# A change to a kernel

A Trainium2 kernel in raw Bass. Each change is traced through the code before it is run; then its result is given, and at the end why.

## The inputs

From the reference program:

~~~python
D_MODEL = 1024
BATCH = 1
SEQ = 512
DEPTH = 1
PLE_DIM = 256
MIX_WIDTH = D_MODEL
ATTN_WIDTH = MIX_WIDTH // 2
CONV_WIDTH = MIX_WIDTH - ATTN_WIDTH
V_DIM = 64
NOPE_DIM = 64
ROPE_DIM = 32
N_ATTN_HEADS = ATTN_WIDTH // V_DIM
Q_RANK = D_MODEL // 4
KV_RANK = D_MODEL // 4
N_CONV_GROUPS = 8
CONV_K = 3
IN_COLS = Q_RANK + KV_RANK + ROPE_DIM + 3 * CONV_WIDTH
D_FF = ((8 * D_MODEL // 3 + 255) // 256) * 256
ROPE_THETA = 10000.0
Q_BLOCK = 128
EPS = 1e-6
DEPTH_2 = 2
CHUNK = 64
N_MIXERS = 2
RET_HEADS = 4
RET_DK = D_MODEL // RET_HEADS
RET_DV = 2 * RET_DK
RET_QK = RET_HEADS * RET_DK
RET_VW = RET_HEADS * RET_DV
ROPE_BASE = 10000.0
ATT_HEADS = 16
ATT_DH = D_MODEL // ATT_HEADS
PAST_CHUNKS = 8
BAND_PAST = PAST_CHUNKS * CHUNK
BAND = (PAST_CHUNKS + 1) * CHUNK
MAX_REL = 256
REL_TABLE = MAX_REL + CHUNK
D_FF_2 = 4 * D_MODEL
_drawn_inputs = setup_inputs
def setup_inputs(seed=0):
    out = dict(first_inputs(seed))
    for name, value in second_inputs(seed + 1).items():
        if name != "x":
            out[name + "_2"] = value
    return out
def setup_inputs(seed=0):
    import zlib
    import numpy as np
    out = dict(_drawn_inputs(seed))
    spreads = {}
    factors = {'ple_norm': 3.065,
     'mix_norm_g_2': 4.024,
     'ret_gn_g_2': 8.0,
     'att_rel_bias_2': 8.0,
     'mlp_norm_g_2': 3.259}
    for name, (base, spread) in spreads.items():
        noise = np.random.default_rng([zlib.crc32(name.encode()), seed]).standard_normal(out[name].shape)
        drawn = base * np.exp(spread * noise) if base else spread * noise
        out[name] = __import__('jax').numpy.asarray(drawn.astype(out[name].dtype))
    for name, factor in factors.items():
        out[name] = (out[name] * factor).astype(out[name].dtype)
    return out
~~~

## The kernel

This version passes the check below. Parts that the changes do not touch are left out, as marked.

~~~python
from contextlib import ExitStack
import concourse.bass as bass
from concourse import mybir
F32 = mybir.dt.float32
F32R = mybir.dt.float32r
I32 = mybir.dt.int32
ALU = mybir.AluOpType
ACT = mybir.ActivationFunctionType
P = 128
S = 512
D = 1024
KD = D // P
CH = 2048
# ... lines 14 to 37 left out
MLP_GROUPS = 4
# ... lines 39 to 48 left out
class Phase:
    def __init__(self, prev, groups, iters=1):
        self.chunks, self.groups, self.iters = len(groups), sum(groups), iters
        self.upto = [sum(groups[:j]) for j in range(len(groups) + 1)]
        self.prev = prev
        if prev is None:
            self.chunk0, self.group0, self.pair0 = 0, 0, (0, 0)
        else:
            self.chunk0 = prev.chunk0 + prev.chunks * prev.iters
            self.group0 = prev.group0 + prev.groups * prev.iters
            self.pair0 = tuple(prev.pair0[p] + prev.pair[p] * prev.iters for p in (0, 1))
        self.odd = self.group0 % 2
        self.pair = tuple((self.groups + (p == self.odd)) // 2 for p in (0, 1))
        assert iters == 1 or self.chunks % 2 == 0
    def chunk(self, j, i=0):
        return Chunk(self, j, i)
    def group(self, pos, i=0):
        return Group(self, pos, i)
class Chunk:
    def __init__(self, ph, j, i):
        self.slot = (ph.chunk0 + j) % 2
        self.number = ph.chunk0 + j + i * ph.chunks
        self.loads = ((ph.chunk0 + j) // 2 + 1) * 16 + i * (ph.chunks // 2 * 16)
        self.early = isinstance(self.number, int) and self.number < 2
        if j >= 2:
            self.two_before = ph.group0 + i * ph.groups + ph.upto[j - 1]
        elif j == 1 and not self.early:
            self.two_before = ph.group0 + i * ph.groups
        elif not self.early:
            p = ph.prev
            self.two_before = ph.group0 - (p.upto[-1] - p.upto[-2])
class Group:
    def __init__(self, ph, pos, i):
        self.pair = (pos + ph.odd) % 2
        self.done = ph.group0 + pos + 1 + i * ph.groups
        self.empty = (ph.pair0[self.pair] + pos // 2) * 2 + i * (2 * ph.pair[self.pair])
        self.virgin = isinstance(self.empty, int) and self.empty == 0
    def bank(self, m):
        return 2 * self.pair + m
    def freed(self, m):
        return self.empty + m + 1
MIX = Phase(None, [1] * 3)
UKV = Phase(MIX, [4])
UQ = Phase(UKV, [4])
CONVS = Phase(UQ, [1] * 5)
WOUT = Phase(CONVS, [1] * 4)
PROJ = Phase(WOUT, [4])
FFN = Phase(PROJ, [1] * 12, 2)
FFN_LAST = Phase(FFN, [1] * 10)
GATE = Phase(FFN_LAST, [1] * 4)
RET = Phase(GATE, [1, 1, 1, 1, 1, 1, 2, 2], RH)
MLP_A = Phase(RET, [1] * 8, MLP_GROUPS)
ATT_ORDER = [(kind, g) for kind, g in zip("qkvqkvqkvqkvoooo", (0, 0, 0, 1, 1, 1, 2, 2, 2, 3, 3, 3, 0, 1, 2, 3))]
ATT = Phase(MLP_A, [4 if kind == "o" else 1 for kind, _ in ATT_ORDER])
ONE_PAIRS = H1 // 2
ONE_QUARTERS = 4 * CONVS.chunks
ONE_EVERY = 5
ATT_PAIRS = H2 // 2
BIAS_AFTER = (6, 8, 9, 11, 12, 14)
ATT_QUARTERS = 4 * (len(ATT_ORDER) - 2)
ATT_FIRST, ATT_EVERY = 3, 6
def pair_at(quarter):
# ... lines 111 to 118 stand in the diff
        self.n, self.split, self.halves = n, split, halves
        self.added = n + 1 if halves else n - 1
        self.index = prev.index + 1 if prev else 0
        self.sq0 = prev.sq0 + prev.n if prev else 0
        self.acc0 = prev.acc0 + prev.added if prev else 0
        self.out0 = prev.out0 + prev.split if prev else 0
N_MIX = Norm(None, 8, 8)
N_Q = Norm(N_MIX, 2, 2)
N_KV = Norm(N_Q, 2, 2)
N_CONVG = Norm(N_KV, 4, 4)
N_ATTG = Norm(N_CONVG, 4, 4)
N_POST = Norm(N_ATTG, 8, 0)
N_FFN = Norm(N_POST, 8, 8)
N_PLE = Norm(N_FFN, 8, 0, halves=True)
N_FPOST = Norm(N_PLE, 8, 0)
N_RET = Norm(N_FPOST, 8, 8, halves=True)
N_MLPA = Norm(N_RET, 8, 8, halves=True)
N_ATT = Norm(N_MLPA, 8, 8, halves=True)
N_MLPB = Norm(N_ATT, 8, 8, halves=True)
N_FINAL = Norm(N_MLPB, 8, 0)
SEMAPHORES = """first_in0 first_in1 first_in2 first_in3 first_hi rows_in pos_in ident_in kr_in ext_in ext_out bias_in0
 bias_in1 bias_in2 bias_in3 decay_in ret_tab_in krep_done out_done raw_ready0 raw_ready1 w_hi_ready w_lo_ready group_done
 pair_free0 pair_free1 memset_done gains_t gains_ready x_t x_copied p_t p_hi p_lo
 norm_sq norm_acc norm_stat norm_ln norm_r col_stat col_ln col_r norm_tmp norm_hi norm_lo
 angle sin_done table kr_hi kr_lo kr_done krope krope_hi krope_lo
 conv_ur conv_tap conv conv_out0 conv_out1 conv_read conv_inv att_weighed w_part kv_hi q_rope qr_hi qr_lo q_nope_hi r_squared ext_built mask_set
 pair_s pair_mx pair_nmx pair_exp pair_rs pair_p pair_t pair_hi pair_lo pair_pv pair_shift pair_o
 post_x o_zero ffn_hi ffn_lo ple_x ple_xhi ple_xlo ple_n ple_e
 ret_part ret_tmp ret_qk_hi ret_qk_lo ret_v ret_v_hi ret_s ret_sd ret_s_hi ret_s_lo ret_pv ret_o
# ... lines 148 to 154 stand in the diff
        def sb(name, shape, dt=F32):
            return ctx.enter_context(nc.sbuf_tensor(name, shape, dt))
        s = {name: ctx.enter_context(nc.semaphore(name)) for name in SEMAPHORES}
        raw_ready = [s["raw_ready0"], s["raw_ready1"]]
        pair_free = [s["pair_free0"], s["pair_free1"]]
        x = sb("x", [P, KD, S])
        o_at = nc.sbuf_base
        o_buf = sb("o_buf", [P, 8, S])
        probs_t = nc.alloc_sbuf_tensor_at("probs_t", (P, 8, S), F32R, offset=o_at)
        hn_hi = sb("hn_hi", [P, KD, S], F32R)
        hn_lo = sb("hn_lo", [P, KD, S], F32R)
        hid_at = nc.sbuf_base
        hid_hi = sb("hid_hi", [P, 16, S], F32R)
        hid_lo = sb("hid_lo", [P, 16, S], F32R)
        e_buf = nc.alloc_sbuf_tensor_at("e_buf", (P, KD, S), F32, offset=hid_at + 8 * S * 4)
        normed_x = nc.alloc_sbuf_tensor_at("normed_x", (P, KD, S), F32, offset=hid_at + 24 * S * 4)
        r_squared_t = nc.alloc_sbuf_tensor_at("r_squared_t", (P, S), F32, offset=hid_at + 27 * S * 4)
        raw = sb("raw", [P, 2, CH])
        w_hi = sb("w_hi", [P, 2, CH], F32R)
        w_lo = sb("w_lo", [P, 2, CH], F32R)
        scr_at = nc.sbuf_base
        scr = sb("scr", [P, 6, S])
        tab = sb("tab", [P, 2, S])
        aux_at = nc.sbuf_base
        aux = sb("aux", [P, 4, S])
        ident = sb("ident", [P, P])
        ones_r = sb("ones_r", [P, P], F32R)
        ones = ones_r[:, :].bitcast(F32)
        sq_halves = nc.alloc_sbuf_tensor_at("sq_halves", (P, 2, S), F32R, offset=scr_at + S * 4)
        aux_halves = nc.alloc_sbuf_tensor_at("aux_halves", (P, 2, S), F32R, offset=aux_at)
        gains = sb("gains", [P, N_GAINS])
        ext_at = nc.sbuf_base
        ext = sb("ext", [H2, EXT])
        att_tmp1 = nc.alloc_sbuf_tensor_at("att_tmp1", (P, S), F32, offset=ext_at)
        freq = sb("freq", [P, 2])
        eps = sb("eps", [P, 1])
        small = sb("small", [P, 5, 8])
        gain_pair = sb("gain_pair", [P, 2])
        rstd = sb("rstd", [P, S])
        ps = ctx.enter_context(nc.psum_tensor("ps", [P, 8, S], F32))
        ssq, sq, tmp, r_bc = scr[:, 0, :], scr[:, 1:3, :], scr[:, 3:5, :], scr[:, 5, :]
        sflat = scr[:, :, :].rearrange("p a b -> p (a b)")
        mx, nmx, sm, rs, r_col = (small[:, n, :] for n in range(5))
        def gain(name, t):
            at = GAIN_AT[name] + t
            return gains[:, at:at + 1]
        block = ctx.enter_context(nc.Block())
        def gain_rows(name):
            lead = " ".join("abc"[:len(T[name].shape) - 1])
            return T[name].rearrange(f"{lead} (t p) -> ({lead} t) p", p=P)
        def ukv_parts():
            slot = UKV.chunk0 % 2
            src = raw[:, slot, :].rearrange("p (k h t c) -> p k t h c", k=2, h=H1, t=2)
            hi_, lo_ = (ap[:, slot, :].rearrange("p (k t h c) -> p k t h c", k=2, t=2, h=H1) for ap in (w_hi, w_lo))
# ... lines 209 to 211 left out
        def uq_parts():
            slot = UQ.chunk0 % 2
            for k in range(2):
                src = raw[:, slot, k * 768:k * 768 + 768].rearrange("p (h c) -> p h c", h=H1)
                def to(start, width):
                    return [ap[:, slot, k * 1024 + start:k * 1024 + start + H1 * width]
                            .rearrange("p (h c) -> p h c", h=H1) for ap in (w_lo, w_hi)]
# ... lines 219 to 351 left out
        def _(sp):
            def load(c, src, k):
                if not c.early:
                    sp.wait_ge(s["w_lo_ready"], c.number - 1)
                cols = src.shape[-1]
                dst = raw[:, c.slot, 0:k * cols].rearrange("p (k c) -> p k c", k=k)
                sp.dma_start(dst, src).then_inc(raw_ready[c.slot], 16)
# ... lines 359 to 361 left out
            first_w = raw[:, 0, :].rearrange("p (k c) -> p k c", k=KD)
            for n in range(4):
                ks, at = slice(2 * n, 2 * n + 2), slice(256 * n, 256 * n + 256)
                sp.dma_start(xt[:, :, at], x_rows[:, :, at]).then_inc(s[f"first_in{n}"], 16)
                sp.dma_start(first_w[:, ks, :], w_in[:, ks, 0:256])\
                    .then_inc(raw_ready[0] if n == 3 else s[f"first_in{n}"], 16)
# ... lines 368 to 440 left out
            load_mlp(MLP_A, 0)
# ... lines 442 to 461 left out
            load_mlp(MLP_B, 1)
            for t in range(4):
                sp.wait_ge(s["fin_left"], t + 1)
                sp.wait_ge(s["fin_right"], t + 1)
# ... lines 466 to 468 left out
        def _(pool):
# ... lines 470 to 478 left out
            pool.wait_ge(raw_ready[1], MIX.chunk(1).loads)
# ... lines 480 to 483 left out
            def lo(number, slot, parts=False, quarters=4):
                pool.wait_ge(s["w_hi_ready"], number + 1)
                for n in range(quarters):
                    at = slice(n * 512, n * 512 + 512)
                    ins = pool.tensor_tensor(w_lo[:, slot, at], raw[:, slot, at], w_hi[:, slot, at].bitcast(F32),
                                             ALU.subtract)
                    if parts and n < 3:
                        ins.then_inc(s["w_part"], 1)
                ins.then_inc(s["w_lo_ready"], 1)
            pool.wait_ge(s["w_lo_ready"], 2)
            lo(MIX.chunk0 + 2, (MIX.chunk0 + 2) % 2)
            pool.wait_ge(s["w_lo_ready"], UQ.chunk0)
            pool.wait_ge(s["w_hi_ready"], UQ.chunk0 + 1)
            for w_lo_part, w_hi_part, raw_part in uq_parts():
                ins = pool.tensor_tensor(w_lo_part, raw_part, w_hi_part.bitcast(F32), ALU.subtract)
            ins.then_inc(s["w_lo_ready"], 1)
            def conv_scaled(half):
                xv = CONV_X[half]
                for m in range(2):
                    pool.wait_ge(pair_free[xv.pair], xv.freed(m))
                    if half == 0 and m == 0:
                        pool.wait_ge(s["r_squared"], 1)
                    u = conv_u[2 * half + m]
                    pool.tensor_tensor(u, u, r_squared, ALU.mult).then_inc(s["conv_ur"], 1)
            for n in range(CONVS.chunks):
                if n == 2:
                    conv_scaled(0)
                lo(CONVS.chunk0 + n, (CONVS.chunk0 + n) % 2)
                if n == 3:
                    conv_scaled(1)
            lo(WOUT.chunk0, WOUT.chunk0 % 2)
            for m in range(2):
                pool.wait_ge(pair_free[CONV_B[0].pair], CONV_B[0].freed(m))
                pool.tensor_tensor(conv_u[m], conv_u[m], rstd[:, :], ALU.mult).then_inc(s["conv_out0"], 1)
            lo(WOUT.chunk0 + 1, (WOUT.chunk0 + 1) % 2)
            lo(WOUT.chunk0 + 2, WOUT.chunk0 % 2, parts=True)
            lo(WOUT.chunk0 + 3, (WOUT.chunk0 + 1) % 2)
            lo(PROJ.chunk0, PROJ.chunk0 % 2)
            for n in range(3):
                lo(FFN.chunk0 + n, (FFN.chunk0 + n) % 2, parts=n == 2)
            first = FFN.chunk0 + 3
            before = (FFN_LAST.chunk0 + 6 - first) // 2
            with pool.Fori(0, before) as i:
                lo(first + 2 * i, first % 2)
                lo(first + 1 + 2 * i, (first + 1) % 2)
            for c in range(first + 2 * before, GATE.chunk0 + 4):
                lo(c, c % 2, parts=c == GATE.chunk0 + 2, quarters=3 if 6 <= c - FFN_LAST.chunk0 < 10 else 4)
            lo(RET.chunk0, RET.chunk0 % 2)
            pool.wait_ge(s["w_lo_ready"], RET.chunk0 + 2)
            def lo_run(first, end):
                after = (end - first) // 2
                with pool.Fori(0, after) as i:
                    lo(first + 2 * i, first % 2)
# ... lines 537 to 561 stand in the diff
                pe.wait_ge(s["w_lo_ready"], c.number + 1)
            def parts_ready(c, earlier):
                def wait(k):
                    if k == 6:
                        chunk_ready(c)
                    elif k % 2 == 0:
                        pe.wait_ge(s["w_part"], earlier + k // 2 + 1)
                return wait
            def three(o, hi, lo, rhs_hi, rhs_lo, start, stop):
                pe.matmul(o, hi, rhs_hi, start=start, stop=False, skip_group_check=True)
                pe.matmul(o, hi, rhs_lo, start=False, stop=False, skip_group_check=True)
                return pe.matmul(o, lo, rhs_hi, start=False, stop=stop, skip_group_check=True)
            def group_empty(g):
                if not g.virgin:
                    pe.wait_ge(pair_free[g.pair], g.empty)
            def product(c, g, kt, cols, m0, act_hi, act_lo, act_wait=None, ks=None, start=True, stop=True):
                hi = w_hi[:, c.slot, 0:kt * cols].rearrange("p (k c) -> p k c", k=kt)
                lo = w_lo[:, c.slot, 0:kt * cols].rearrange("p (k c) -> p k c", k=kt)
                ks = ks or range(kt)
                if start:
                    group_empty(g)
                for k in ks:
                    if act_wait is not None:
                        act_wait(k)
                    for m in range(2):
                        at = slice((m0 + m) * P, (m0 + m) * P + P)
                        ins = three(ps[:, g.bank(m), :], hi[:, k, at], lo[:, k, at],
                                    act_hi[:, k, :], act_lo[:, k, :], start and k == ks[0], stop and k == ks[-1])
                if stop:
                    ins.then_inc(s["group_done"], 1)
                return ins
            def normed(norm):
                return lambda k: pe.wait_ge(s["norm_lo"], norm.out0 + k + 1)
            def stat(norm, total=ssq):
                pe.wait_ge(s["norm_acc"], norm.acc0 + norm.n - 1)
                if norm.index:
                    pe.wait_ge(s["norm_ln"], norm.index)
                pe.matmul(ps[:, 7, :], ones[:, :], total, start=True, stop=True).then_inc(s["norm_stat"], 1)
            def stat_halves(norm, half, halves=sq_halves):
                pe.wait_ge(s["norm_acc"], norm.acc0 + norm.n + half)
                if half == 0:
                    pe.wait_ge(s["norm_ln"], norm.index)
                ins = pe.matmul(ps[:, 7, :], ones_r[:, :], halves[:, half, :],
                                start=half == 0, stop=half == 1, skip_group_check=True)
                if half:
                    ins.then_inc(s["norm_stat"], 1)
            def stat_columns(norm):
                pe.wait_ge(s["norm_acc"], norm.acc0 + norm.n - 1)
                for t in range(4):
# ... lines 611 to 662 left out
            hi = w_hi[:, c.slot, :].rearrange("p (k t c) -> p k t c", k=2, t=2)
            lo = w_lo[:, c.slot, :].rearrange("p (k t c) -> p k t c", k=2, t=2)
            pe.wait_ge(s["norm_lo"], N_KV.out0 + 2)
            for n in range(2):
# ... lines 667 to 673 left out
                ins.then_inc(s["group_done"], 1)
            for n in range(2):
# ... lines 676 to 682 left out
                ins.then_inc(s["group_done"], 1)
            c = UQ.chunk(0)
            chunk_ready(c)
            hi = w_hi[:, c.slot, :].rearrange("p (k c) -> p k c", k=2)
            lo = w_lo[:, c.slot, :].rearrange("p (k c) -> p k c", k=2)
            pe.wait_ge(s["norm_lo"], N_Q.out0 + 2)
            for n, tiles in enumerate(((4, 6), (5, 7), (0, 1), (2, 3))):
# ... lines 690 to 696 left out
                ins.then_inc(s["group_done"], 1)
            def pair_scores(a, tiles):
                p = a.p
                for t in tiles:
                    if t == 1 and tiles is ALL_TILES:
# ... lines 702 to 827 left out
            def ffn_first():
# ... lines 829 to 832 left out
                hi, lo = (ap[:, c.slot, :].rearrange("p (k c) -> p k c", k=KD) for ap in (w_hi, w_lo))
# ... lines 834 to 845 left out
            def ffn(ph, i, g_hid, kt, first=False):
                for j in range(kt // 2):
# ... lines 848 to 850 left out
                    for n in range(2):
# ... lines 852 to 856 left out
                        if ph is FFN and not first and j == 0 and n == 0:
# ... lines 858 to 877 left out
            hi, lo = (ap[:, c.slot, :].rearrange("p (k c) -> p k c", k=KD) for ap in (w_hi, w_lo))
# ... lines 879 to 896 left out
            def values_half(h, half):
                c = RET.chunk(2 + half, h)
                chunk_ready(c)
                hi, lo = (ap[:, c.slot, :].rearrange("p (k c) -> p k c", k=4) for ap in (w_hi, w_lo))
# ... lines 901 to 909 left out
                ins.then_inc(s["group_done"], 1)
# ... lines 911 to 971 left out
            def last_down(c, g):
                hi = w_hi[:, c.slot, :].rearrange("p (k c) -> p k c", k=KD)
                lo = w_lo[:, c.slot, :].rearrange("p (k c) -> p k c", k=KD)
                group_empty(g)
                for m in range(2):
# ... lines 977 to 980 left out
                    ins.then_inc(s["fin_half"] if m == 0 else s["group_done"], 1)
            def mlp(ph, norm, base, to_end=False):
                def body(i, first=False, last=False):
# ... lines 984 to 988 left out
                    for m in range(4):
# ... lines 990 to 992 left out
                        else:
                            product(ph.chunk(4 + m, i), ph.group(4 + m, i), 8, 256, 0, hid_hi, hid_lo,
                                    (lambda k: pe.wait_ge(s["mlp_lo"], base + i * 8 + k + 1)) if m == 0 else None)
# ... lines 996 to 1000 left out
            mlp(MLP_A, N_MLPA, 0)
            def token_quarter(c, g, t):
                hi = w_hi[:, c.slot, :].rearrange("p (k c) -> p k c", k=KD)
                lo = w_lo[:, c.slot, :].rearrange("p (k c) -> p k c", k=KD)
# ... lines 1005 to 1010 left out
                if t == 3:
                    ins.then_inc(s["group_done"], 1)
            def att_quarter(j, n):
# ... lines 1014 to 1019 left out
                elif kind == "o":
# ... lines 1021 to 1023 left out
                    hi, lo = (ap[:, c.slot, :].rearrange("p (k c) -> p k c", k=2) for ap in (w_hi, w_lo))
# ... lines 1025 to 1030 left out
                    ins.then_inc(s["group_done"], 1)
# ... lines 1032 to 1040 left out
            for quarter in range(ATT_QUARTERS):
                p, phase = pair_at(quarter)
                if 0 <= p < ATT_PAIRS:
                    a = PAIRS[p]
                    if phase == 0:
                        if a.half == 0:
                            pe.wait_ge(s["att_in_lo"], a.group * 4 + 4)
# ... lines 1048 to 1050 left out
                            pe.wait_ge(a.sem("mx"), 8 * a.nth + 2)
                        else:
                            pair_scores(a, LATE)
                    if phase == 3:
                        pair_transposes(a, 0)
                    if phase == 4:
                        if a.half == 0:
                            g = ATT.group(ATT.upto[ATT_ORDER.index(("v", a.group))])
                            pe.wait_ge(pair_free[g.pair], g.freed(1))
                        pair_values(a, 0)
                        pair_transposes(a, 1)
                    if phase == 5:
                        pair_values(a, 1)
                att_quarter(2 + quarter // 4, quarter % 4)
            mlp(MLP_B, N_MLPB, MLP_GROUPS * 8, to_end=True)
            def final_transposes(features, tokens):
                for f in features:
                    pe.wait_ge(s["fin_tmp"], f + 1)
                    for t in tokens:
                        ins = pe.transpose(final_ps(t, f), normed_x[:, f, t * P:(t + 1) * P], ident[:, :])
                ins.then_inc(s["fin_t"], 1)
            pe.wait_ge(s["norm_ln"], N_MLPB.index + 1)
            final_transposes(range(4), range(4))
            g = MLP_B.group(7, MLP_GROUPS - 1)
            pe.wait_ge(pair_free[g.pair], g.freed(1))
            g = MLP_B.group(6, MLP_GROUPS - 1)
            pe.wait_ge(pair_free[g.pair], g.freed(1))
            final_transposes((4,), range(4))
            pe.wait_ge(s["norm_acc"], N_FINAL.acc0 + KD - 1)
            for t in range(4):
                ins = pe.matmul(final_stat[:, t:t + 1], ssq[:, t * P:(t + 1) * P], ones[:, 0:1], start=True, stop=True,
                                skip_group_check=True)
            ins.then_inc(s["col_stat"], 1)
            final_transposes((5, 6, 7), range(2))
            final_transposes((5, 6, 7), (2,))
            pe.wait_ge(s["col_ln"], 3)
            final_transposes((5, 6, 7), (3,))
        @block.scalar
        def _(act):
            def split(c, columns=CH):
                act.wait_ge(raw_ready[c.slot], c.loads)
                if not c.early:
                    act.wait_ge(s["group_done"], c.two_before)
                act.activation(w_hi[:, c.slot, 0:columns], raw[:, c.slot, 0:columns], ACT.Copy)\
                    .then_inc(s["w_hi_ready"], 1)
            def split_negated(ph, c):
                act.wait_ge(raw_ready[c.slot], c.loads)
                act.wait_ge(s["group_done"], c.two_before)
                for half in range(2):
# ... lines 1100 to 1106 stand in the diff
                act.activation(dst, ps[:, g.bank(m), :], func).then_inc(pair_free[g.pair], 1)
            def square(norm, t, src, into=sq):
                if t == 0:
                    if norm.index:
                        act.wait_ge(s["norm_stat"], norm.index)
                    act.activation(ssq, src, ACT.Square).then_inc(s["norm_sq"], 1)
                else:
                    used = norm.acc0 + max(0, t - 2)
                    if used:
                        act.wait_ge(s["norm_acc"], used)
                    act.activation(into[:, t % 2, :], src, ACT.Square).then_inc(s["norm_sq"], 1)
            def rsqrt_columns(nth, dim, columns=ps[:, 6, 0:4]):
                act.wait_ge(s["col_stat"], nth + 1)
                act.activation(r_col[:, 0:4], columns, ACT.Ln, scale=1.0 / dim, bias=eps[:, 0:1])\
                    .then_inc(s["col_ln"], 1)
                act.wait_ge(s["col_ln"], nth + 1)
                act.activation(r_col[:, 0:4], r_col[:, 0:4], ACT.Exp, scale=-0.5).then_inc(s["col_r"], 1)
            def rsqrt(norm, dim, r=r_bc):
                act.wait_ge(s["norm_stat"], norm.index + 1)
                act.activation(r, ps[:, 7, :], ACT.Ln, scale=1.0 / dim, bias=eps[:, 0:1])\
                    .then_inc(s["norm_ln"], 1)
                act.wait_ge(s["norm_ln"], norm.index + 1)
                act.activation(r, r, ACT.Exp, scale=-0.5).then_inc(s["norm_r"], 1)
            def hi_tile(norm, t, dst):
                before = N_MIX.split + (N_CONVG.split if norm is N_ATTG else 0)
                act.wait_ge(s["norm_tmp"], norm.out0 - before + t + 1)
                act.activation(dst, tmp[:, t % 2, :], ACT.Copy).then_inc(s["norm_hi"], 1)
            def gained_hi(norm, t, at):
                act.activation(hn_hi[:, t, :], x[:, t, :], ACT.Copy, scale=gain(*at)).then_inc(s["norm_hi"], 1)
            def gained_x(norm, adding, name, row, ph):
                for t in range(KD):
                    g = adding[t // 2]
                    act.wait_ge(pair_free[g.pair], g.freed(t % 2))
                    gained_hi(norm, t, (name, row + t))
                    if t < 2:
                        square(norm, t, x[:, t, :])
                split_negated(ph, ph.chunk(1))
                for t in range(2, KD):
                    square(norm, t, x[:, t, :])
            n0 = GAIN_ROWS[0][1]
            act.dma_start(ident[:, :], T["c_ident"]).then_inc(s["ident_in"], 16)
            act.dma_start(aux[0:n0, 1, 0:P], gain_rows(GAIN_ROWS[0][0])).then_inc(s["ident_in"], 16)
            act.preload_act_table_set("natural_log_exp_and_others")
            act.wait_ge(s["gains_t"], 1)
            act.activation(gains[:, 0:n0], ps[:, 6, 0:n0], ACT.Copy).then_inc(s["gains_ready"], 1)
            act.wait_ge(s["gains_ready"], 1)
            def x_kept(f):
                act.wait_ge(s["norm_lo"], N_MIX.out0 + f + 1)
                act.activation(x[:, f, :], ps[:, 4 + f % 4, :], ACT.Copy).then_inc(s["x_copied"], 1)
# ... lines 1156 to 1158 left out
            def first_high(n):
                if n == 3:
                    act.wait_ge(raw_ready[0], MIX.chunk(0).loads)
# ... lines 1162 to 1164 left out
                act.activation(w_hi[:, 0, at], raw[:, 0, at], ACT.Copy)\
                    .then_inc(s["w_hi_ready" if n == 3 else "first_hi"], 1)
# ... lines 1167 to 1176 left out
            split(MIX.chunk(1))
# ... lines 1178 to 1186 left out
            split(MIX.chunk(2))
# ... lines 1188 to 1203 left out
            def split_parts(c, parts):
                act.wait_ge(raw_ready[c.slot], c.loads)
                act.wait_ge(s["group_done"], c.two_before)
                for _w_lo, w_hi_part, raw_part in parts:
                    ins = act.activation(w_hi_part, raw_part, ACT.Copy)
                ins.then_inc(s["w_hi_ready"], 1)
# ... lines 1210 to 1227 left out
            act.wait_ge(raw_ready[UQ.chunk(0).slot], UQ.chunk(0).loads)
# ... lines 1229 to 1233 left out
            ins.then_inc(s["w_hi_ready"], 1)
# ... lines 1235 to 1243 left out
            split(CONVS.chunk(0))
# ... lines 1245 to 1257 left out
            split(CONVS.chunk(1))
# ... lines 1259 to 1286 left out
            for quarter in range(ONE_QUARTERS + 1):
                p, phase = divmod(quarter - 1, ONE_EVERY)
                a = ONES[p]
                if quarter == ONE_QUARTERS:
                    act.wait_ge(s["conv_read"], 1)
                    conv_hi(0)
                    split(WOUT.chunk(1))
# ... lines 1294 to 1303 left out
                if quarter in (4, 8, 12, 16):
                    n = quarter // 4 + 1
                    split(CONVS.chunk(n) if n < CONVS.chunks else WOUT.chunk(0))
# ... lines 1307 to 1334 left out
            for m, following in enumerate((WOUT.chunk(2), WOUT.chunk(3), PROJ.chunk(0), None)):
                g = WOUT.group(m)
                group_ready(g)
                if following:
                    split(following)
# ... lines 1340 to 1353 left out
            split(FFN.chunk(0))
# ... lines 1355 to 1357 left out
            for n, t in enumerate(FFN_ORDER):
# ... lines 1359 to 1364 left out
                if n == 2:
                    split(FFN.chunk(1))
                    copy_e(3)
            for n, t in enumerate(FFN_ORDER):
                if n == 4:
                    split(FFN.chunk(2))
                if n >= 2:
                    square(N_FFN, n, x[:, t, :])
            split(FFN.chunk(3))
# ... lines 1374 to 1376 left out
            def gate_up(ph, i, g_hid, pairs, first=False):
                for j in range(pairs):
                    gate, up = ph.group(2 * j, i), ph.group(2 * j + 1, i)
                    if ph is FFN and j == 0:
# ... lines 1381 to 1388 left out
                    for m in range(2):
# ... lines 1390 to 1393 left out
                        act.activation(sq[:, m, :], sq[:, m, :], ACT.Silu).then_inc(s["ffn_silu"], 1)
                    columns = 6 * 256 if ph is FFN_LAST and j == pairs - 1 else CH
                    if j or not first:
                        split(ph.chunk(2 * j + 2, i), columns)
                    group_ready(up)
                    if j or not first:
                        split(ph.chunk(2 * j + 3, i), columns)
                    for m in range(2):
                        act.wait_ge(s["ffn_part"], g_hid + 2 * j + m + 1)
                        act.activation(hid_hi[:, 2 * j + m, :], tmp[:, m, :], ACT.Copy).then_inc(s["ffn_hi"], 1)
                    if ph is FFN:
                        for n in range(2):
                            spread_ext(8 * i + 2 * j + n)
            for i in range(2):
                gate_up(FFN, i, i * 8, 4, first=i == 0)
                for m in range(4):
                    split(FFN.chunk(10 + m, i))
# ... lines 1411 to 1415 left out
            for m in range(4):
                g = FFN_LAST.group(6 + m)
                group_ready(g)
                if m < 3:
                    split(FFN_LAST.chunk(8 + m), 6 * 256 if m < 2 else CH)
# ... lines 1421 to 1429 left out
            split(FFN_LAST.chunk(11))
            rsqrt(N_FPOST, D)
            for n, t in enumerate(GATE_ORDER):
# ... lines 1433 to 1436 left out
                if n == GATE_SPLIT + 2:
                    group_ready(GATE.group(0))
                    split(GATE.chunk(2))
# ... lines 1440 to 1444 left out
            split(GATE.chunk(3))
# ... lines 1446 to 1448 left out
            for m in range(1, 4):
                g = GATE.group(m)
                group_ready(g)
                if m == 2:
                    split(RET.chunk(0))
# ... lines 1454 to 1466 left out
            split(RET.chunk(1))
# ... lines 1468 to 1474 left out
            split(RET.chunk(2))
# ... lines 1476 to 1488 left out
            def head(h, first=False):
                if not first:
                    split(RET.chunk(1, h))
                for n in range(2):
# ... lines 1493 to 1496 left out
                    if n or not first:
                        split(RET.chunk(n + 2, h))
# ... lines 1499 to 1504 left out
                split(RET.chunk(4, h))
# ... lines 1506 to 1518 left out
                split(RET.chunk(5, h))
# ... lines 1520 to 1525 left out
                split(RET.chunk(6, h))
# ... lines 1527 to 1537 left out
                split(RET.chunk(7, h))
                act.preload_act_table_set("natural_log_exp_and_others")
                split(RET.chunk(8, h))
# ... lines 1541 to 1543 left out
            def mlp(ph, norm, base, next_norm, next_gain):
                def up(i, first=False):
                    for m in range(4):
# ... lines 1547 to 1551 left out
                        if m:
                            act.wait_ge(s["mlp_lo"], base + i * 8 + 2 * m)
                        for t in range(2):
                            act.wait_ge(pair_free[g.pair], g.freed(t))
                            act.activation(tmp[:, t, :], sq[:, t, :], ACT.Square).then_inc(s["mlp_sq"], 1)
                        for t in range(2):
                            act.wait_ge(s["mlp_sq"], base + i * 8 + 2 * m + t + 1)
                            act.activation(hid_hi[:, 2 * m + t, :], tmp[:, t, :], ACT.Copy)\
                                .then_inc(s["mlp_hi"], 1)
# ... lines 1561 to 1570 left out
                for m in range(4):
# ... lines 1572 to 1577 left out
                    if following and m == 2:
                        split(following)
# ... lines 1580 to 1584 left out
                    if following and m == 3:
                        split(following)
            gained_x(N_MLPA, [RET.group(n, RH - 1) for n in range(6, 10)], "mlp_norm_g_2", 0, MLP_A)
            mlp(MLP_A, N_MLPA, 0, N_ATT, ("mix_norm_g_2", 8))
            def take(j):
                kind, four = ATT_ORDER[j]
                g, slot = ATT.group(ATT.upto[j]), 8 * (four % 2)
                if kind == "v":
                    group_ready(g)
                    for t in range(4):
                        at = slice((t % 2) * 256, (t % 2) * 256 + 256)
                        act.activation(token_parts(four, t)[0], ps[:, g.bank(t // 2), at].rearrange("p (h c) -> p h c", h=4),
                                       ACT.Copy, scale=r_col[:, t:t + 1]).then_inc(s["att_in_hi"], 1)
                elif kind != "o":
                    for m in range(2):
                        act.wait_ge(pair_free[g.pair], g.freed(m))
                        act.activation(hid_hi[:, slot + 2 * "qk".index(kind) + m, :], att_tmp[m], ACT.Copy)\
                            .then_inc(s["att_in_hi"], 1)
# ... lines 1603 to 1605 left out
            split(ATT.chunk(2))
            take(0)
            group_ready(ATT.group(1))
            split(ATT.chunk(3))
            take(1)
            def pair_out_hi(p):
                if p == 5:
                    act.wait_ge(s["group_done"], ATT.group(ATT.upto[ATT_ORDER.index(("v", 3))]).done)
                act.wait_ge(s["pair_o"], 2 * PAIRS[p].nth + 2)
                act.activation(PAIRS[p].out(0), o_sum, ACT.Copy).then_inc(s["two_ohi"], 1)
            def next_split(quarter):
                j = 1 + quarter // 4
                group_ready(ATT.group(ATT.upto[j + 1] - 1))
                split(ATT.chunk(j + 2) if j < 14 else MLP_B.chunk(0))
# ... lines 1620 to 1648 left out
            gained_x(N_MLPB, [ATT.group(ATT.groups - n) for n in (4, 3, 2, 1)], "mlp_norm_g_2", 8, MLP_B)
            mlp(MLP_B, N_MLPB, MLP_GROUPS * 8, N_FINAL, None)
            rsqrt_columns(2, D, final_stat)
            act.wait_ge(s["col_r"], 3)
            act.wait_ge(s["fin_t"], 1)
            for t in range(4):
                act.activation(final_xt[:, t, 0:512], final_ps(t, 0, 4), ACT.Copy, scale=r_col[:, t:t + 1])\
                    .then_inc(s["fin_left"], 1)
        @block.vector
        def _(dve):
            def sums(norm, t, squares=sq):
# ... lines 1660 to 1662 left out
                dve.tensor_tensor(ssq, ssq, squares[:, t % 2, :], ALU.add).then_inc(s["norm_acc"], 1)
                if norm.halves and t == norm.n - 1:
                    dve.wait_ge(s["norm_acc"], norm.acc0 + norm.n - 1)
                    halves = aux_halves if norm is N_PLE else sq_halves
# ... lines 1667 to 1691 left out
            def values_lo(h):
                for t in range(4):
# ... lines 1694 to 1698 left out
                    dve.scalar_tensor_tensor(hid_lo[:, 4 + t, :], o_buf[:, 4 + t, :], nmx[:, t:t + 1],
                                             hid_hi[:, 4 + t, :].bitcast(F32), ALU.add, ALU.subtract)\
# ... lines 1701 to 1703 left out
            def group_ready(g):
                dve.wait_ge(s["group_done"], g.done)
            def add_to(g, m, dst):
                dve.tensor_tensor(dst, ps[:, g.bank(m), :], dst, ALU.add).then_inc(pair_free[g.pair], 1)
            hn, hid = (hn_hi, hn_lo), (hid_hi, hid_lo)
            def first_low(n):
                at = slice(n * 512, n * 512 + 512)
                if n == 3:
                    dve.wait_ge(s["w_hi_ready"], 1)
                else:
                    dve.wait_ge(s["first_hi"], n + 1)
                dve.tensor_tensor(w_lo[:, 0, at], raw[:, 0, at], w_hi[:, 0, at].bitcast(F32), ALU.subtract)\
# ... lines 1716 to 1720 left out
            def angle_less(n, period):
                dve.wait_ge(s["angle"], n)
                dve.scalar_tensor_tensor(angle, turns, -period, angle, ALU.mult, ALU.add).then_inc(s["angle"], 1)
# ... lines 1724 to 1736 left out
            dve.tensor_scalar(turns, angle, INV_TWO_PI, ROUND, ALU.mult, ALU.add).then_inc(s["angle"], 1)
# ... lines 1738 to 1745 left out
            dve.wait_ge(s["w_hi_ready"], 2)
            for n in range(4):
                at = slice(n * 512, n * 512 + 512)
                dve.tensor_tensor(w_lo[:, 1, at], raw[:, 1, at], w_hi[:, 1, at].bitcast(F32), ALU.subtract)\
# ... lines 1750 to 1774 left out
            dve.tensor_scalar(ext[:, 0:255], ext[:, 0:255], ext[:, 255:256], None, ALU.add)\
# ... lines 1776 to 1783 left out
            dve.tensor_scalar(tab[:, 0, :], tab[:, 0, :], -2.0, 1.0, ALU.mult, ALU.add).then_inc(s["table"], 1)
# ... lines 1785 to 1788 left out
            dve.wait_ge(s["w_lo_ready"], UKV.chunk0)
            dve.wait_ge(s["w_hi_ready"], UKV.chunk0 + 1)
# ... lines 1791 to 1799 left out
            dve.tensor_tensor(aux[0:32, 0, :], aux[0:32, 0, :], aux[0:32, 2, :], ALU.add)\
# ... lines 1801 to 1822 left out
            for r in range(2):
# ... lines 1824 to 1830 left out
                dve.tensor_tensor(tmp[:, r, :], tmp[:, r, :], sq[:, r, :], ALU.add).then_inc(s["q_rope"], 1)
# ... lines 1832 to 1845 left out
            def pair_masked(a, tiles, at=MASK_AT):
                for t, b in tiles:
                    dve.wait_ge(a.sem("s"), 8 * a.nth + at[t, b])
                    col = 4 * b + t
                    dve.tensor_tensor_reduce(a.score_sb(b, t), a.score_ps(b, t), a.bias(b, t), a.scale, FMIN, ALU.add,
# ... lines 1851 to 1869 left out
            def pair_sum(a, b):
                here = a.rows(b)
                dve.wait_ge(a.sem("shift"), 2 * a.nth + b + 1)
                dve.tensor_tensor(a.summed(b), a.out_ps(b)[here, :], o_shift[here, :], ALU.add).then_inc(a.sem("o"), 1)
# ... lines 1874 to 1880 left out
            def conv_taps(half):
                for tap in (1, 2):
                    for m in range(2):
# ... lines 1884 to 1888 left out
                        dve.scalar_tensor_tensor(y[:, tap:], u[:, 0:S - tap], w, y[:, tap:], ALU.mult, ALU.add)\
# ... lines 1890 to 1938 left out
            for norm, squares in ((N_CONVG, conv_squares), (N_ATTG, att_squares)):
                for t in range(1, 4):
# ... lines 1941 to 1943 left out
                    dve.tensor_tensor(squares[0], squares[0], squares[t], ALU.add).then_inc(s["norm_acc"], 1)
# ... lines 1945 to 1997 left out
            for n, t in enumerate(FFN_ORDER):
# ... lines 1999 to 2001 left out
                dve.tensor_tensor(x[:, t, :], x[:, t, :], tmp[:, n % 2, :], ALU.add).then_inc(s["post_x"], 1)
# ... lines 2003 to 2012 left out
            for m in range(2):
                dve.wait_ge(s["apart_scaled"], m + 1)
                dve.tensor_tensor(aux[:, 2 + m, :], ps[:, first.bank(m), :], aux[:, 2 + m, :], ALU.add)\
# ... lines 2016 to 2018 left out
            def ffn(ph, i, g_hid, kt, next_norm=None):
                for j in range(kt // 2):
                    gate, up = ph.group(2 * j, i), ph.group(2 * j + 1, i)
                    done = g_hid + 2 * j
                    if ph is FFN and j == 0 and not g_hid:
# ... lines 2024 to 2029 left out
                    else:
                        group_ready(gate)
                        if j:
                            dve.wait_ge(s["ffn_part"], done)
# ... lines 2034 to 2040 left out
                    for m in range(2):
                        dve.wait_ge(s["ffn_silu"], done + m + 1)
                        dve.wait_ge(pair_free[up.pair], up.freed(m))
                        dve.tensor_tensor(tmp[:, m, :], tmp[:, m, :], sq[:, m, :], ALU.mult)\
                            .then_inc(s["ffn_part"], 1)
# ... lines 2046 to 2050 left out
                    if next_norm is None and i == 0 and j == 2:
                        dve.memset(o_buf[:, :, :], 0.0).then_inc(s["o_zero"], 1)
                        dve.wait_ge(s["o_zero"], 1)
                for m in range(4):
# ... lines 2055 to 2070 left out
                    for t in (2 * m, 2 * m + 1):
                        if ph is FFN and i == 0 and t:
                            sums(N_PLE, t, aux[:, 0:2, :])
                        if ph is FFN and i == 1:
# ... lines 2075 to 2086 left out
            for n, t in enumerate(GATE_ORDER):
# ... lines 2088 to 2090 left out
                dve.tensor_tensor(x[:, t, :], x[:, t, :], tmp[:, n % 2, :], ALU.add).then_inc(s["ple_x"], 1)
# ... lines 2092 to 2101 left out
            for m in range(2):
                dve.wait_ge(s["apart_scaled"], 2 + m + 1)
                dve.wait_ge(pair_free[first.pair], first.freed(m))
                dve.tensor_tensor(aux[:, 2 + m, :], aux[:, m, :], aux[:, 2 + m, :], ALU.add).then_inc(s["apart_sum"], 1)
            dve.wait_ge(s["ple_n"], KD)
            def gated(m, t):
# ... lines 2108 to 2117 left out
                dve.tensor_tensor(x[:, k, :], x[:, k, :], tmp[:, t, :], ALU.add).then_inc(s["ple_e"], 1)
# ... lines 2119 to 2136 left out
            dve.wait_ge(s["w_lo_ready"], c.number)
            dve.wait_ge(s["w_hi_ready"], c.number + 1)
            for n in range(4):
                at = slice(n * 512, n * 512 + 512)
                ins = dve.tensor_tensor(w_lo[:, c.slot, at], raw[:, c.slot, at], w_hi[:, c.slot, at].bitcast(F32),
# ... lines 2142 to 2148 left out
            for table in (cos, sin):
                dve.tensor_tensor(table, table, r_bc, ALU.mult).then_inc(s["tab_scaled"], 1)
            dve.wait_ge(s["tab_scaled"], 2)
            dve.wait_ge(s["decay_in"], 16)
            def head(h, last_head=False):
                last = RET.group(1, h)
                dve.wait_ge(pair_free[last.pair], last.empty)
                for n in range(2):
# ... lines 2157 to 2169 left out
                    dve.tensor_tensor(tmp[:, 1, :], tmp[:, 1, :], sq[:, 1, :], ALU.add).then_inc(s["ret_tmp"], 1)
# ... lines 2171 to 2185 left out
                for t in range(1, 4):
# ... lines 2187 to 2189 left out
                    dve.tensor_tensor(ssq, ssq, sq[:, t % 2, :], ALU.add).then_inc(s["ret_acc"], 1)
# ... lines 2191 to 2230 left out
            def final_gained(g, t, f):
                dve.wait_ge(pair_free[g.pair], g.freed(t))
                dve.tensor_scalar(normed_x[:, f, :], x[:, f, :], gain("final_norm_g_2", f), None, ALU.mult)\
                    .then_inc(s["fin_tmp"], 1)
# ... lines 2235 to 2238 left out
            def mlp(ph, norm, base, next_norm, next_gain):
                dve.wait_ge(s["norm_r"], norm.index + 1)
                def body(i):
                    last = isinstance(i, int)
                    for m in range(4):
                        g = ph.group(m, i)
                        group_ready(g)
                        if m:
                            dve.wait_ge(s["mlp_sq"], base + i * 8 + 2 * m)
# ... lines 2248 to 2250 left out
                        for t in range(2):
                            dve.wait_ge(s["mlp_hi"], base + i * 8 + 2 * m + t + 1)
                            dve.tensor_tensor(hid_lo[:, 2 * m + t, :], tmp[:, t, :],
                                              hid_hi[:, 2 * m + t, :].bitcast(F32), ALU.subtract)\
                                .then_inc(s["mlp_lo"], 1)
                    for m in range(4):
                        g = ph.group(4 + m, i)
                        if last and not next_gain and m == 3:
                            dve.wait_ge(s["fin_half"], 1)
# ... lines 2260 to 2279 left out
            mlp(MLP_A, N_MLPA, 0, N_ATT, ("mix_norm_g_2", 8))
            dve.wait_ge(s["norm_r"], N_ATT.index + 1)
            def scale(j):
                kind, four = ATT_ORDER[j]
                if kind in "qk":
# ... lines 2285 to 2287 left out
                    if before:
                        dve.wait_ge(s["att_in_lo"], before)
# ... lines 2290 to 2293 left out
            def take(j):
                kind, four = ATT_ORDER[j]
                slot = 8 * (four % 2)
                if kind == "v":
                    g = ATT.group(ATT.upto[j])
                    for t in range(4):
                        at = slice((t % 2) * 256, (t % 2) * 256 + 256)
                        hi_part, lo_part = token_parts(four, t)
                        dve.wait_ge(s["att_in_hi"], four * 8 + 4 + t // 2 * 2 + 2)
# ... lines 2303 to 2306 left out
                elif kind != "o":
                    at = 2 * "qk".index(kind)
                    for m in range(2):
                        dve.wait_ge(s["att_in_hi"], four * 8 + at + m + 1)
                        dve.tensor_tensor(hid_lo[:, slot + at + m, :], att_tmp[m],
                                          hid_hi[:, slot + at + m, :].bitcast(F32), ALU.subtract)\
                            .then_inc(s["att_in_lo"], 1)
# ... lines 2314 to 2391 left out
            mlp(MLP_B, N_MLPB, MLP_GROUPS * 8, N_FINAL, None)
            dve.wait_ge(s["col_r"], 3)
            for t in range(4):
                dve.wait_ge(s["fin_t"], (3, 3, 4, 5)[t])
                dve.tensor_scalar(final_xt[:, t, 512:1024], final_ps(t, 4, 4), r_col[:, t:t + 1], None, ALU.mult)\
                    .then_inc(s["fin_right"], 1)
# ... lines 2398 to 2438 left out
~~~

## The check

Each version is built for the chip and then run in the instruction-level simulator with its race detector on. The run must end, and the outputs must be finite and agree with the reference within bounds. A version can fail by a data race, a semaphore race, a deadlock, NaN or inf, wrong values, a read of memory that it has not written, or a refusal by the build. The simulator fills memory that was never written with NaN and refuses most reads of bytes that still belong to an earlier tile.

## Change 1, to the kernel above

~~~diff
--- before.py
+++ after.py
@@ -111,8 +111,6 @@
     return divmod(quarter - ATT_FIRST, ATT_EVERY) if quarter >= ATT_FIRST else (-1, -1)
 MLP_B = Phase(ATT, [1] * 8, MLP_GROUPS)
 BY_DMA = MLP_A.chunks * MLP_A.iters - 1
-def dma_index(ph, number):
-    return number - ph.chunk0 - 1 + (BY_DMA if ph is MLP_B else 0)
 N_CHUNKS = MLP_B.chunk0 + MLP_B.chunks * MLP_B.iters
 class Norm:
     def __init__(self, prev, n, split, halves=False):
@@ -148,7 +146,7 @@
  ret_v_mean ret_v_lo ret_sq ret_acc ret_var ret_ln ret_rstd ret_ys ret_gate ret_y ret_y_hi ret_y_lo
  two_ohi two_olo
  gain_pair ffn_old_hi ffn_old_lo apart_done apart_scaled apart_sum gate_old_hi gate_old_lo gate_old_done gate_e_hi gate_e_lo gate_sig gate_read
- neg_ready lo_first_in lo_second_in mlp_sq mlp_hi mlp_lo att_in_hi att_in_lo tab_scaled ffn_silu ffn_part fin_tmp fin_t fin_half fin_left fin_right""".split()
+ neg_ready lo_first_in lo_second_in hi_in mlp_sq mlp_hi mlp_lo att_in_hi att_in_lo tab_scaled ffn_silu ffn_part fin_tmp fin_t fin_half fin_left fin_right""".split()
 def build(nc, T, out):
     ext_rows = nc.dram_tensor("ext_rows", (H2, 64, EXT), F32, kind="Internal").ap()
     with ExitStack() as ctx:
@@ -537,25 +535,31 @@
                     lo(first + 1 + 2 * i, (first + 1) % 2)
                 for c in range(first + 2 * after, end):
                     lo(c, c % 2)
-            def lo_added(n, slot, number):
+            def split_added(ph, n):
+                c = ph.chunk((n - 1) % ph.chunks + 2, (n - 1) // ph.chunks) if n else ph.chunk(1)
+                n += BY_DMA if ph is MLP_B else 0
                 halves = ((slice(0, 1024), s["lo_first_in"]), (slice(1024, 2048), s["lo_second_in"]))
+                pool.wait_ge(raw_ready[c.slot], c.loads)
+                pool.wait_ge(s["group_done"], c.two_before)
+                pool.dma_start(w_hi[:, c.slot, :], raw[:, c.slot, :]).then_inc(s["hi_in"], 16)
                 for half, (at, landed) in enumerate(halves):
                     pool.wait_ge(s["neg_ready"], 2 * n + half + 1)
-                    pool.dma_start(w_lo[:, slot, at], raw[:, slot, at], accum_op=ALU.add).then_inc(landed, 16)
-                pool.wait_ge(s["w_hi_ready"], number + 1)
+                    pool.dma_start(w_lo[:, c.slot, at], raw[:, c.slot, at], accum_op=ALU.add).then_inc(landed, 16)
+                pool.wait_ge(s["hi_in"], 16 * n + 16)
+                pool.nop().then_inc(s["w_hi_ready"], 1)
                 for _at, landed in halves:
                     pool.wait_ge(landed, 16 * n + 16)
                 pool.nop().then_inc(s["w_lo_ready"], 1)
-            def lo_added_run(ph):
+            def split_added_run(ph):
                 first = ph.chunk0 + 1
-                n = dma_index(ph, first)
                 pool.wait_ge(s["w_lo_ready"], first)
-                for m in range(BY_DMA):
-                    lo_added(n + m, (first + m) % 2, first + m)
+                pool.wait_ge(s["w_hi_ready"], first)
+                for n in range(BY_DMA):
+                    split_added(ph, n)
             lo_run(RET.chunk0 + 2, MLP_A.chunk0 + 1)
-            lo_added_run(MLP_A)
+            split_added_run(MLP_A)
             lo_run(ATT.chunk0, MLP_B.chunk0 + 1)
-            lo_added_run(MLP_B)
+            split_added_run(MLP_B)
         @block.tensor
         def _(pe):
             def chunk_ready(c):
@@ -1100,7 +1104,6 @@
                     at = slice(1024 * half, 1024 * half + 1024)
                     act.activation(w_lo[:, c.slot, at], raw[:, c.slot, at], ACT.Copy, scale=-1.0)\
                         .then_inc(s["neg_ready"], 1)
-                act.activation(w_hi[:, c.slot, :], raw[:, c.slot, :], ACT.Copy).then_inc(s["w_hi_ready"], 1)
             def group_ready(g):
                 act.wait_ge(s["group_done"], g.done)
             def copy_out(g, m, dst, func=ACT.Copy):
~~~

### Trace

1. Hunks in order.
 (a) `dma_index` is removed.
 (b) `hi_in` joins `SEMAPHORES`.
 (c) `lo_added` and `lo_added_run` become `split_added` and `split_added_run` on pool. Each chunk gains waits on `raw_ready` and `group_done`, and a DMA from `raw[:, slot, :]` to `w_hi[:, slot, :]` on `hi_in`. The wait on `w_hi_ready` per chunk becomes a wait on `hi_in`, followed by a nop that increments `w_hi_ready`. One wait `w_hi_ready >= first` is added before the run.
 (d) `split_negated` on ACT loses its write of `w_hi` and its increment of `w_hi_ready`.

2. Names. The printed uses of `dma_index` are its definition and the line in `lo_added_run`, and both are gone. `hi_in` is created by `s = {name: ...}` over the list, so it exists and starts unused. Omitted lines cannot be searched for either name.

3. Does the index formula name the right chunks? MLP_A has 8 chunks and 4 iterations, so `BY_DMA` is 31.
 n=0 gives chunk(1), number chunk0+1.
 n=1 gives chunk(2,0).
 n=6 gives 5%8+2 = 7, number chunk0+7.
 n=7 gives chunk(8,0), number chunk0+8, with two_before group0+upto[7] = group0+7. That is the end of chunk 6, two earlier.
 n=8 gives chunk(9,0), with upto[8] = 8, the end of chunk 7.
 n=9 gives chunk(2,1), number chunk0+10, with two_before group0+8+1 = group0+9, the end of chunk 8.
 n=30 gives 29%8+2 = 7 and i=3, number chunk0+31, the last.
 `upto` has nine entries, so index 8 exists. Numbers run chunk0+1 to chunk0+31 without a gap.

4. Slots and load counts. Chunk(8,0) has loads ((chunk0+8)//2+1)*16. Chunk(0,1) would have (chunk0//2+1)*16 + 64, the same. Chunk(9,0) agrees with chunk(1,1) likewise. All of these values are plain integers, so no register is involved in `wait_ge`. The `raw_ready` wait therefore names the right load.

5. Counts across the two phases. `n += BY_DMA` stands after `c` is computed, so the chunk uses the local n and the semaphores use the global one. For MLP_A, `neg_ready` targets are 1,2 at n=0 and 61,62 at n=30. For MLP_B they begin at 63,64. ACT gives two per chunk from `split_negated`. `hi_in` targets are 16, 32, up to 496, then 512 up to 992. Each is waited for before the next `hi_in` DMA is issued, so no two transfers share a count in flight. The Trainium skill's DMA page warns about exactly that sharing, and here it cannot occur.

6. Can the new DMA overwrite `w_hi` while PE reads the older chunk? Take number q in slot q%2. The last reader is PE's product for q-2. The line `pool.wait_ge(s["group_done"], c.two_before)` stands before `dma_start`, and `group_done` rises on the last matmul of that product. For n=0, two_before is group0, after the last RET chunk before chunk0, which is q-2. The older writer of those bytes was ordered before PE's reads.
 Pool's own earlier reads of `w_hi` in `lo(...)` are finished once `w_lo_ready >= first` holds, because that increment rides on the last `tensor_tensor`. Both reader kinds are covered.

7. Can PE read `w_hi` before the DMA has landed? `chunk_ready` prints a wait on `w_lo_ready >= c.number + 1`. Pool increments it with a nop after waits on `hi_in`, `lo_first_in` and `lo_second_in` at the full 16n+16. A nop does not wait for engine work in flight, according to the PSUM page of the Trainium skill, but here the data come from DMAs whose completion the same sequencer has already awaited. PE is ordered behind all three transfers.

8. Can SP reload `raw` while the `w_hi` DMA still reads it? The load of chunk q+2 waits `w_lo_ready >= q+1`, which follows the `hi_in` wait. ACT's negation also reads `raw`; it is behind `neg_ready`, which pool awaits too. The first read of `raw` by pool follows `raw_ready`. Two readers at once, ACT and the DMA, are harmless.

9. Is the accumulate into `w_lo` disturbed? It touches `w_lo` only, while the new DMA touches `w_hi`. The halves are disjoint, and each is issued after its own negation. The earlier ordering remains.

10. Does the second writer of `w_hi_ready` upset a wait? At entry, the increments for numbers 0..first-1 are complete, by `pool.wait_ge(s["w_hi_ready"], first)`. During the run pool alone increments.
 At the exit let N = ATT.chunk0. ACT's split(N) needs group N-2 and load N, which needs `w_lo_ready >= N-1`. It may precede pool's nop for N-1, so these two increments are unordered. The wait that matters is `lo(N)` with `w_hi_ready >= N+1`, issued by pool after its own nop for N-1. It needs all N+1 increments, so ACT's for N must be in.
 Could ACT's increment for N+1 stand in? Its load needs `w_lo_ready >= N`, after pool's nop, and ACT issues N before it. No wait at value N remains, since the old per-chunk wait has been deleted. Printed DVE waits on this semaphore come earlier, and PE's printed chunk wait uses `w_lo_ready`. The unordered pair has no printed wait to mislead.

11. Deadlock? Pool at q waits for group q-2. PE finishes that with `w_lo_ready` already given for q-2, plus the activity of ACT and DVE, which have no printed wait on pool for q. ACT itself waits for the same `two_before` before negating. At q = first the needed group is RET's last. No cycle appears.

12. Legality and values. Source F32 and destination F32R is a cast, which the DMA page allows only from GpSimd; pool is the issuer. Each partition moves 8 KiB of contiguous bytes over 128 partitions, with unit step. The old form gave `w_hi` the ACT rounding of raw and `w_lo` its negation, to which raw is added. The new `w_hi` must round as ACT's output does so that hi plus lo restores raw. The page says a float32r destination always casts; the Trainium skill does not say whether the two roundings agree bit for bit. An unrounded copy would leave an error of the size of `w_lo`.

13. Removed ACT write. `split_negated` still waits on raw and on the group before writing `w_lo`, and its only lost product is `w_hi`, now supplied by pool for all 62 chunks. Its call lines for the loop are partly omitted, but the counts matched `neg_ready` two per chunk before. ACT's later split in the same slot waits for PE's group, which follows the landed DMA.

14. Weighing. No certain fault is found. The riskiest new access is the DMA write of `w_hi`, closed on one side by `pool.wait_ge(s["group_done"], c.two_before)` and on the other by `pool.wait_ge(s["hi_in"], 16 * n + 16)` before the `w_lo_ready` nop. The remaining risks are the rounding of the cast, and a detector objecting to the unordered increments at the ATT handover. The forecast is a pass.

Verdict before the run: it passes the check (chance of passing: 73 in 100).

### Result

The version passed the check.

## Why change 1 passed

A near version failed with a data race:

~~~text
RaceCondition: Single-core race (core 0)
WRITE(w_hi) without proper synchronization with prior op READ(w_hi) which is PE instruction #5074, but this WRITE is only synchronized with PE instructions through #5072. The current op is SDMA packets on SWDGE queue 0 (qPoolDynamic) engines 0,1,2,3,4,5,6,7,8,9,10,11,12,13,14,15 (#27 on engine 0).
Prior Instruction I-6167 :  PE Matmult out=[dt.float32@ps_set:[[4096, 128], [1, 512]]] in=[dt.float32r@hid_lo_set:[[8192, 128], [1, 512]], dt.float32r@w_hi_set+2048:[[4096, 128], [1, 128]]] start_tensor_calc=False stop_tensor_calc=False tile_size=(128, 128) tile_position=(0, 0) 
[cut]
~~~

From that version to this one:

~~~diff
--- before.py
+++ after.py
@@ -112,4 +112,5 @@
 MLP_B = Phase(ATT, [1] * 8, MLP_GROUPS)
 BY_DMA = MLP_A.chunks * MLP_A.iters - 1
+N_CHUNKS = MLP_B.chunk0 + MLP_B.chunks * MLP_B.iters
 class Norm:
     def __init__(self, prev, n, split, halves=False):
@@ -536,5 +537,5 @@
                     lo(c, c % 2)
             def split_added(ph, n):
-                c = ph.chunk((n + 1) % ph.chunks, (n + 1) // ph.chunks)
+                c = ph.chunk((n - 1) % ph.chunks + 2, (n - 1) // ph.chunks) if n else ph.chunk(1)
                 n += BY_DMA if ph is MLP_B else 0
                 halves = ((slice(0, 1024), s["lo_first_in"]), (slice(1024, 2048), s["lo_second_in"]))
~~~

The weakest place is the index passed to `ph.chunk` in `split_added`. `Chunk` computes `two_before` for j=0 as `ph.group0 - (p.upto[-1] - p.upto[-2])`, with no term in i. A j=0 chunk of a later iteration would therefore wait for a count that passed long before.

The passing line `ph.chunk((n - 1) % ph.chunks + 2, (n - 1) // ph.chunks) if n else ph.chunk(1)` only gives j=1 once and then j from 2 to 9. At n=7 it gives chunk(8,0), with `two_before` = group0+7. That is the end of chunk 6, the last reader of that slot.

The near version's `ph.chunk((n + 1) % ph.chunks, (n + 1) // ph.chunks)` gives chunk(0,1) at n=7. It has the same number, slot and loads, but waits for only group0-2. The message shows an SWDGE write of `w_hi` unordered with PE matmul #5074, synchronized only through #5072. That matmul reads `w_hi_set+2048` (slot 1) with `hid_lo_set`, so it is a down product. MLP_A.chunk0 is odd, so chunk0+8 lies in slot 1. The pair is likely this DMA and a chunk 6 read, since the message does not name the chunk.

The deciding rule, a wait that reaches the slot's last reader, comes from the code. The message confirms that its absence races.

On a chip. No chip run of this version is shown, and a pass in the simulator leaves that open.

The trace in hindsight. The forecast was right. Steps 3 and 6 decided it. Step 3 recounted n=7 as j=8 with `two_before` group0+7, and step 6 tied that wait to the slot's last PE reader. Neither step noted that j=0 with i above 0 would give a stale count, which is why the formula has its odd form.

The counts hold: 31 chunks per phase, `neg_ready` 61,62 then 63,64, and `hi_in` 496, 512 and 992.

Two doubts are settled for the simulator only: the cast's rounding in step 12, and the unordered `w_hi_ready` increments in step 10. Steps 2 and 13 rested partly on left-out lines.

To carry over. When a DMA's guard is taken from a loop-indexed helper, evaluate every field at the iteration boundary. Two index pairs can agree in number, slot and load count yet differ in the wait that protects the last reader.
